# A change to a kernel

A Trainium2 kernel in raw Bass for eight cores. Each change is traced through the code before it is run; then its result is given, and at the end why.

## The reference

~~~python
import functools
import jax, jax.numpy as jnp
from jax import lax
import numpy as np
D_MODEL = 2048
BATCH = 4
SEQ = 2048
DEPTH = 1
DEC_BATCH = 128
DEC_SEQ = 8
PAST_LEN = 16384
PAGE_SIZE = 128
ATTN_WIDTH = D_MODEL // 2
CONV_CH = D_MODEL - ATTN_WIDTH
HEAD_DIM = 64
N_HEADS = ATTN_WIDTH // HEAD_DIM
N_KV_HEADS = max(1, N_HEADS // 4)
GROUP = N_HEADS // N_KV_HEADS
KV_WIDTH = N_KV_HEADS * HEAD_DIM
WINDOW = 128
BLOCK = 128
CONV_K = 3
D_FF = ((8 * D_MODEL // 3 + 255) // 256) * 256
IN_WIDTH = ATTN_WIDTH + 2 * KV_WIDTH + 3 * CONV_CH
SPLITS = [ATTN_WIDTH, ATTN_WIDTH + KV_WIDTH, ATTN_WIDTH + 2 * KV_WIDTH,
          ATTN_WIDTH + 2 * KV_WIDTH + CONV_CH, ATTN_WIDTH + 2 * KV_WIDTH + 2 * CONV_CH]
EPS = 1e-6
NEG = -1e30
kernel_name = "hymba_swa_sink_shortconv_convffn_step"
def _rmsnorm(x, g):
    xf = x.astype(jnp.float32)
    y = xf * lax.rsqrt(jnp.mean(xf * xf, axis=-1, keepdims=True) + EPS) * g.astype(jnp.float32)
    return y.astype(x.dtype)
def _alibi_slopes():
    h = jnp.arange(1, N_HEADS + 1, dtype=jnp.float32)
    return jnp.exp2(-8.0 * h / N_HEADS).reshape(N_KV_HEADS, GROUP)
def _sink_attend(q, k, v, dist, valid, sinks):
    s = jnp.einsum('...qkgd,...skd->...kgqs', q, k,
                   preferred_element_type=jnp.float32) * (HEAD_DIM ** -0.5)
    slopes = _alibi_slopes()[:, :, None, None]
    s = jnp.where(valid, s - slopes * dist, NEG)
    sink = sinks.astype(jnp.float32).reshape(N_KV_HEADS, GROUP)[:, :, None]
    m = jnp.maximum(jnp.max(s, axis=-1), sink)
    p = jnp.exp(s - m[..., None])
    denom = jnp.sum(p, axis=-1) + jnp.exp(sink - m)
    w = (p / denom[..., None]).astype(v.dtype)
    return jnp.einsum('...kgqs,...skd->...qkgd', w, v)
def _attend_prompt(q, k, v, sinks):
    b, t = q.shape[:2]
    nb = t // BLOCK
    qb = q.reshape(b, nb, BLOCK, N_KV_HEADS, GROUP, HEAD_DIM)
    def with_prev(a):
        a = a.reshape(b, nb, BLOCK, N_KV_HEADS, HEAD_DIM)
        prev = jnp.concatenate([jnp.zeros_like(a[:, :1]), a[:, :-1]], axis=1)
        return jnp.concatenate([prev, a], axis=2)
    qi = jnp.arange(BLOCK)[:, None]
    kj = jnp.arange(2 * BLOCK)[None, :]
    dist = qi - kj + BLOCK
    key_pos = jnp.arange(nb)[:, None, None] * BLOCK + kj[None] - BLOCK
    valid = (dist >= 0) & (dist <= WINDOW) & (key_pos >= 0)
    out = _sink_attend(qb, with_prev(k), with_prev(v), dist.astype(jnp.float32),
                       valid[:, None, None], sinks)
    return out.reshape(b, t, ATTN_WIDTH)
def _attend_sample(q, k, v, sinks, k_buf, v_buf):
    b, t = q.shape[:2]
    kk = jnp.concatenate([k_buf.astype(k.dtype), k], axis=1)
    vv = jnp.concatenate([v_buf.astype(v.dtype), v], axis=1)
    qi = jnp.arange(t)[:, None]
    kj = jnp.arange(WINDOW + t)[None, :]
    dist = qi + WINDOW - kj
    valid = (dist >= 0) & (dist <= WINDOW)
    out = _sink_attend(q.reshape(b, t, N_KV_HEADS, GROUP, HEAD_DIM), kk, vv,
                       dist.astype(jnp.float32), valid, sinks)
    return out.reshape(b, t, ATTN_WIDTH)
def _causal_dwconv(u, prev, w):
    t = u.shape[1]
    ext = jnp.concatenate([prev.astype(u.dtype), u], axis=1)
    out = w[0] * ext[:, 0:t]
    for j in range(1, CONV_K):
        out = out + w[j] * ext[:, j:j + t]
    return out, ext[:, t:]
def _layer(x, attend_fn, conv_prev, ffn_prev, g_attn_norm, w_in, attn_sinks, conv_w,
           g_out_attn, g_out_conv, w_out, g_ffn_norm, w_gate, w_up, ffn_conv_w, ffn_conv_b, w_down):
    b, t, _ = x.shape
    h = _rmsnorm(x, g_attn_norm)
    q, k, v, gate_b, gate_c, u_in = jnp.split(h @ w_in, SPLITS, axis=-1)
    k = k.reshape(b, t, N_KV_HEADS, HEAD_DIM)
    v = v.reshape(b, t, N_KV_HEADS, HEAD_DIM)
    attn = attend_fn(q, k, v, attn_sinks)
    conv_out, conv_state = _causal_dwconv(gate_c * u_in, conv_prev, conv_w)
    sconv = gate_b * conv_out
    mixed = jnp.concatenate([_rmsnorm(attn, g_out_attn), _rmsnorm(sconv, g_out_conv)], axis=-1)
    x = x + mixed @ w_out
    h = _rmsnorm(x, g_ffn_norm)
    a, ffn_state = _causal_dwconv(h @ w_gate, ffn_prev, ffn_conv_w)
    x = x + (jax.nn.silu(a + ffn_conv_b) * (h @ w_up)) @ w_down
    return x, k, v, conv_state, ffn_state
def setup_inputs(seed: int = 0) -> dict:
    key = jax.random.key(seed)
    ks = jax.random.split(key, 24)
    f32 = jnp.float32
    nrm = lambda k, shape, s=1.0: (jax.random.normal(k, shape, f32) * s).astype(f32)
    gain = lambda k, shape: 1.0 + 0.02 * jax.random.normal(k, shape, f32)
    return {
        "x_prompt": nrm(ks[0], (BATCH, SEQ, D_MODEL)),
        "x_sample": nrm(ks[1], (DEC_BATCH, DEC_SEQ, D_MODEL)),
        "cache_k_window": nrm(ks[2], (DEPTH, DEC_BATCH, WINDOW, N_KV_HEADS, HEAD_DIM)),
        "cache_v_window": nrm(ks[3], (DEPTH, DEC_BATCH, WINDOW, N_KV_HEADS, HEAD_DIM)),
        "state_conv": nrm(ks[4], (DEPTH, DEC_BATCH, CONV_K - 1, CONV_CH)),
        "state_ffn_conv": nrm(ks[5], (DEPTH, DEC_BATCH, CONV_K - 1, D_FF)),
        "g_attn_norm": gain(ks[6], (DEPTH, D_MODEL)),
        "w_in": nrm(ks[7], (DEPTH, D_MODEL, IN_WIDTH), D_MODEL ** -0.5),
        "attn_sinks": nrm(ks[8], (DEPTH, N_HEADS), 0.5),
        "conv_w": nrm(ks[9], (DEPTH, CONV_K, CONV_CH), CONV_K ** -0.5),
        "g_out_attn": gain(ks[10], (DEPTH, ATTN_WIDTH)),
        "g_out_conv": gain(ks[11], (DEPTH, CONV_CH)),
        "w_out": nrm(ks[12], (DEPTH, D_MODEL, D_MODEL), D_MODEL ** -0.5),
        "g_ffn_norm": gain(ks[13], (DEPTH, D_MODEL)),
        "w_gate": nrm(ks[14], (DEPTH, D_MODEL, D_FF), D_MODEL ** -0.5),
        "w_up": nrm(ks[15], (DEPTH, D_MODEL, D_FF), D_MODEL ** -0.5),
        "ffn_conv_w": nrm(ks[16], (DEPTH, CONV_K, D_FF), CONV_K ** -0.5),
        "ffn_conv_b": nrm(ks[17], (DEPTH, D_FF), 0.01),
        "w_down": nrm(ks[18], (DEPTH, D_FF, D_MODEL), D_FF ** -0.5),
        "g_final": gain(ks[19], (D_MODEL,)),
    }
def reference(x_prompt, x_sample, cache_k_window, cache_v_window, state_conv, state_ffn_conv,
              g_attn_norm, w_in, attn_sinks, conv_w, g_out_attn, g_out_conv, w_out,
              g_ffn_norm, w_gate, w_up, ffn_conv_w, ffn_conv_b, w_down, g_final):
    yp, ys = x_prompt, x_sample
    bp = x_prompt.shape[0]
    kwp, vwp, cvp, ffp = [], [], [], []
    kws, vws, cvs, ffs = [], [], [], []
    for l in range(DEPTH):
        w = (g_attn_norm[l], w_in[l], attn_sinks[l], conv_w[l], g_out_attn[l], g_out_conv[l],
             w_out[l], g_ffn_norm[l], w_gate[l], w_up[l], ffn_conv_w[l], ffn_conv_b[l], w_down[l])
        conv0 = jnp.zeros((bp, CONV_K - 1, CONV_CH), yp.dtype)
        ffn0 = jnp.zeros((bp, CONV_K - 1, D_FF), yp.dtype)
        yp, kp, vp, cp, fp = _layer(yp, _attend_prompt, conv0, ffn0, *w)
        kwp.append(kp[:, -WINDOW:])
        vwp.append(vp[:, -WINDOW:])
        cvp.append(cp)
        ffp.append(fp)
        att_s = functools.partial(_attend_sample, k_buf=cache_k_window[l], v_buf=cache_v_window[l])
        ys, k_s, v_s, c_s, f_s = _layer(ys, att_s, state_conv[l], state_ffn_conv[l], *w)
        kws.append(jnp.concatenate([cache_k_window[l].astype(k_s.dtype), k_s], axis=1)[:, -WINDOW:])
        vws.append(jnp.concatenate([cache_v_window[l].astype(v_s.dtype), v_s], axis=1)[:, -WINDOW:])
        cvs.append(c_s)
        ffs.append(f_s)
    y_prompt = _rmsnorm(yp, g_final)
    y_sample = _rmsnorm(ys, g_final)
    return (y_prompt, y_sample,
            jnp.stack(kwp), jnp.stack(vwp), jnp.stack(cvp), jnp.stack(ffp),
            jnp.stack(kws), jnp.stack(vws), jnp.stack(cvs), jnp.stack(ffs))
~~~

## The kernel

This version passes the check below. Parts that the changes do not touch are left out, as marked.

~~~python
import numpy as np
from contextlib import ExitStack
import concourse.bass as bass
import concourse.mybir as mybir
from concourse.bass_utils import run_bass_kernel_spmd
F32 = mybir.dt.float32
BF16 = mybir.dt.bfloat16
F16 = mybir.dt.float16
ALU = mybir.AluOpType
AF = mybir.ActivationFunctionType
AX = mybir.AxisListType
_ESZ = {F32: 4, BF16: 2, F16: 2}
D = 2048
DFF = 5632
NFF = 44
NT = 1282
NC = 1154
# ... lines 18 to 20 left out
class _Op:
    __slots__ = ("eng", "fn", "deps", "dmadeps", "sig", "semval", "dma", "dsem", "dval", "prev_same_sem", "vc")
class Tracker:
    CE = ("pe", "act", "dve", "pool")
    def __init__(self, nc, es, same_engine_sync=True, nq=12):
# ... lines 26 to 33 left out
        self.csem = {e: es.enter_context(nc.semaphore("s_" + e)) for e in self.CE}
        self.nq = nq
        self.qsem = {q: [es.enter_context(nc.semaphore(f"q_{q}{i}")) for i in range(nq)] for q in ("sp", "pool")}
# ... lines 37 to 47 left out
        ps, pn = pat[0]
# ... lines 49 to 67 left out
    def add(self, eng, fn, reads, writes, dma=None):
        op = _Op()
        op.eng = eng
        op.fn = fn
        op.dma = dma
# ... lines 73 to 149 left out
    def emit(self):
# ... lines 151 to 162 left out
        for op in self.ops:
# ... lines 164 to 170 left out
            if op.dma is not None and op.prev_same_sem is not None:
# ... lines 172 to 185 left out
        for q in self.qsem:
            for slot in range(self.nq):
                j = self.qlast[q][slot]
                if j is not None:
                    p = self.ops[j]
                    wait("sp", p.dsem, p.dval)
        return cnt
    def dma(self, q, out, in_, after=(), wr=()):
        eo = self.eobj[q]
        return self.add(q, lambda: eo.dma_start(out=out, in_=in_), [in_, *after], [out, *wr], dma=q)
    def mm(self, out, lhsT, rhs, start=True, stop=True, skip=False):
        nc = self.nc
        kw = {"skip_group_check": True} if skip else {}
        return self.add("pe", lambda: nc.tensor.matmul(out, lhsT, rhs, start=start, stop=stop, **kw), [lhsT, rhs], [out])
# ... lines 200 to 202 left out
    def act(self, out, in_, func, bias=None, scale=1.0, accum_out=None):
# ... lines 204 to 213 left out
        wr = [out]
# ... lines 215 to 218 left out
    def tt(self, eng, out, in0, in1, op):
        eo = self.eobj[eng]
        return self.add(eng, lambda: eo.tensor_tensor(out=out, in0=in0, in1=in1, op=op), [in0, in1], [out])
    def ts(self, eng, out, in0, s1, s2, op0, op1=None):
# ... lines 223 to 232 left out
    def stt(self, eng, out, in0, scalar, in1, op0, op1):
        eo = self.eobj[eng]
        rd = [in0, in1]
        if not isinstance(scalar, (int, float)):
            rd.append(scalar)
        return self.add(eng, lambda: eo.scalar_tensor_tensor(out=out, in0=in0, scalar=scalar, in1=in1, op0=op0, op1=op1), rd, [out])
    def copy(self, eng, out, in_):
        if eng == "act":
            nc = self.nc
            return self.add("act", lambda: nc.scalar.copy(out=out, in_=in_), [in_], [out])
        eo = self.eobj[eng]
        return self.add(eng, lambda: eo.tensor_copy(out=out, in_=in_), [in_], [out])
# ... lines 245 to 253 left out
V_GA, V_GF, V_GOC, V_CW, V_FW, V_FB, V_GN, V_N = 0, 16, 32, 40, 64, 196, 240, 256
C_BO = V_N
C_BP = C_BO + 16
C_BN = C_BP + 16
# ... lines 258 to 266 left out
C_GA = C_SH + 16
# ... lines 268 to 271 left out
O_ONE = 1024
O_ST = O_ONE + 512
O_C = O_ST + 768
O_GOA = O_C + 4 * (C_N - V_N)
O_BC = O_GOA + 4096
O_WR = 11776
O_P = O_WR + 32768
O_Z = O_P + 74864
assert O_BC + 2688 <= O_WR and O_C + 9472 <= O_WR
TX = [(0, 386), (386, 770), (770, 1282)]
# ... lines 282 to 284 left out
WINS = 18
TW = (289, 288)
# ... lines 287 to 299 stand in the diff
    with ExitStack() as es:
        T = Tracker(nc, es, same_engine_sync=same_engine_sync)
        def DI(name, shape):
# ... lines 303 to 305 left out
        def DO(name, shape):
            t = nc.dram_tensor(name, list(shape), F32, kind="ExternalOutput")
            T.dram.add(t.name)
            return t.ap()
        xt_d = [DI(f"xt{i}", (128, 16, b - a)) for i, (a, b) in enumerate(TX)]
        xw_d = [DI(f"xw{t}", (16, 128, 2 * TW[t])) for t in range(2)]
        ck_d = DI("ck", (16, 120, 256))
        cv_d = DI("cv", (16, 120, 256))
# ... lines 314 to 316 left out
        sft_d = DI("sft", (128, NFF * 32))
# ... lines 318 to 322 left out
        x2_d = nc.dram_tensor("x2s", [16, 128, NC], F32).ap()
        ac_d = nc.dram_tensor("acs", [16, 128, 7 * 576], F16).ap()
        T.dram.update([x2_d.tensor.name, ac_d.tensor.name])
        cf_d = DI("cf", (128, C_N))
# ... lines 327 to 332 stand in the diff
        ffp_d = DO("ffp", (128, NFF * 2))
        ffs_d = DO("ffs", (128, NFF * 32))
        kws_d = DO("kws", (16, 120, 256))
        vws_d = DO("vws", (16, 120, 256))
        arena = es.enter_context(nc.sbuf_tensor("arena", [128, ARENA_BYTES // 4], F32))
        psall = es.enter_context(nc.psum_tensor("psb", [128, 4096], F32))
        psb = [psall[:, 512 * i:512 * i + 512] for i in range(8)]
        def V(off, shape, dt=F32):
# ... lines 341 to 363 left out
        onesf = V(O_ONE, [128])
# ... lines 365 to 367 left out
        def col(o):
            return cfv(o, 1)
# ... lines 370 to 377 left out
        epsc = small[:, 28:29]
# ... lines 379 to 382 left out
        ehp = small[:, 112:128]
        EhO = small[:, 128:136].bitcast(BF16)
# ... lines 385 to 390 stand in the diff
        vtm = V(o, [11, 260], BF16); o += 5720
        QT = V(o, [4, NC], F16); o += 9232
# ... lines 393 to 395 left out
        mixedT = V(O_Z, [16, NC], F16)
# ... lines 397 to 416 left out
        rA = V(o, [NC]); o += 4616
        accB = V(o, [NC]); o += 4616
        O_M = o
        scT = V(o, [8, 32]); o += 1024
        cuk = V(o, [8, 34]); o += 1088
# ... lines 422 to 424 left out
        T.memset("dve", epsc, EPS)
        wslot = {}
        def wload(i):
# ... lines 428 to 434 stand in the diff
            T.dma("pool", dst.rearrange("p (a b) -> p a b", a=2), src.rearrange("p (a b) -> p a b", a=2), after=after)
        def wk(i, k, c, n=128):
            return wslot[i].rearrange("p (k c) -> p k c", k=16)[:, k, c * 128:c * 128 + n]
        st0 = [V(O_Z, [16, 386]), V(O_Z + 32768, [16, 384]), V(O_Z, [16, 512])]
        S4 = [V(O_Z + 57344, [4, b - a]) for a, b in TX]
        Sq = [V(O_Z + 57344 + 8192, [4, b - a]) for a, b in TX]
        def xload(t, after=()):
# ... lines 442 to 479 left out
        wput(1, WR4[1], win_d[1], after=[xq(0, 2)])
        wput(2, WR4[2], win_d[2], after=[xq(0, 3)])
        xload(1, after=[wslot[1][:, 0:1]])
        wput(3, WR4[3], win_d[3], after=[xq(1, 1)])
# ... lines 484 to 521 left out
        def flush(p):
            for f in p:
                f()
        p = [k_task(0, 0), k_task(1, 0)]
        xload(2, after=[xq(1, 3)])
# ... lines 527 to 831 left out
        def run(pr, dense, keep=2, hook=None):
# ... lines 833 to 897 left out
        def rB_calc(ti, bank):
            a, b = BT[ti]
            W = b - a
            T.mm(psb[bank][:, 0:W], onesf, accB[:, a:b])
            ln = lnt[:, 0:W]
            T.tt("dve", ln, psb[bank][:, 0:W], r1q[:, a + 2:b + 2], ALU.mult)
            T.act(ln, ln, AF.Ln, bias=epsc, scale=1.0 / 1024)
            T.act(ln, ln, AF.Exp, scale=-0.5)
            T.tt("dve", accB[:, a:b], ln, r1[:, a + 128:b + 128], ALU.mult)
# ... lines 907 to 918 left out
        def rA_calc():
# ... lines 920 to 925 left out
            T.act(rA[:, 1026:1154], ls, AF.Exp, scale=-0.5)
            T.copy("act", rA[:, 0:2], psb[6][:, 0:2])
            for hh in range(2):
# ... lines 929 to 1011 stand in the diff
        def hnorm(eng, t, q, k0=0, k1=8):
            W = TW[t]
            v = hq[t][:, q, k0:k1, 0:W]
            T.tt(eng, v, v, r2[t][:, q % 2, 0:W].unsqueeze(1).to_broadcast([128, k1 - k0, W]), ALU.mult)
        def hsum(t, o_, a_, b_, eng="dve"):
            W = TW[t]
# ... lines 1018 to 1029 stand in the diff
            S1 = A21 if inplace else S[:, 3]
            return [lambda: T.tt("dve", S[:, 0], A11, A21, ALU.subtract),
# ... lines 1032 to 1061 stand in the diff
                for it in [x for x in self.q if tag is None or x[3] == tag]:
# ... lines 1063 to 1118 stand in the diff
        aslot = [V(o_, [7, 576], F16) for o_ in A_OFF]
        bslt = [V(o_, [7, 576], F16) for o_ in B_OFF]
# ... lines 1121 to 1123 left out
        def wA(A, B, S, inplace):
            def f(name, k):
                if name == "P1":
                    return A[:, B[0] + k, 0:128]
                if name == "P2":
                    return A[:, B[1] + k, 0:128]
                if name == "P4":
                    return A[:, B[1] + k, 128:256]
                if name == "P5":
                    return A[:, B[0] + k, 128:256] if inplace else S[:, 3, k, :]
                return S[:, {"P6": 1, "P7": 0, "P3": 2}[name], k, :]
            return f
        nd = {"i": 0}
        def double(units, nk, hook, pre=None):
# ... lines 1138 to 1148 left out
                    hook(name, u, used)
        def gpost(kind, p, t):
# ... lines 1151 to 1157 stand in the diff
                for o_, s_, g_ in parts:
                    i0, i1 = ps[:, s_], None if tmp is None else tmp[:, s_]
                    if g_:
                        i0 = i0.rearrange("p (s t) -> p s t", s=16)
                        i1 = i1.rearrange("p (s t) -> p s t", s=16)
                    if tmp is None:
                        T.copy(eng, o_, i0)
                    else:
                        T.tt(eng, o_, i0, i1, ALU.add)
                return 0.4 * len(parts)
            def post(name, ps, u):
# ... lines 1169 to 1181 left out
                else:
                    put("act", 1, 0, ps[0], None)
# ... lines 1184 to 1194 stand in the diff
                T.act(c_, g_[:, 0:L], AF.Copy, scale=col(V_FW + f))
            def tail():
                T.act(c_, c_, AF.Silu, bias=col(V_FB + f))
                T.copy("act", ffpk[:, f, :], g_[:, 1024:1026])
                T.copy("act", keep[:, f, :].rearrange("p (s r) -> p s r", s=16), e_[:, :, 8:10])
            def t1_():
# ... lines 1201 to 1213 stand in the diff
                 u_[:, 1026:1154].rearrange("p (s t) -> p s t", s=16), ext(s_)[:, :, 0:8], ALU.mult)
        def asums(p):
            a = aslt(p)
            w = R3T if p in RND[3] else 576
            f = lambda o_, x_, y_: lambda: T.tt("dve", a[:, o_, 0:w], a[:, x_, 0:w], a[:, y_, 0:w], ALU.subtract)
            out = [f(4, 3, 1), f(1, 1, 0), f(5, 3, 1), f(6, 2, 5)]
# ... lines 1220 to 1266 stand in the diff
                return
            nk = len(RND[r])
            wput(("d", i), V(dpos(r, o_), [512 * nk], F16), wd_d[r][o_])
# ... lines 1270 to 1272 left out
        def dS(i):
            r, o_ = i // 8, i % 8
# ... lines 1275 to 1277 left out
        def dsums(i):
            n = len(RND[i // 8])
            return sums(dA(i), (0, n), n, dS(i), False)
# ... lines 1281 to 1313 stand in the diff
            p = RND[r][i]
            T.dma("sp", OPS[r][i].rearrange("p a b -> p (a b)"), ac_d[p], after=[("acs", 0, 1, p, p + 1)])
        for oc in range(2, 16):
# ... lines 1317 to 1326 stand in the diff
                sa, sb, sf = tD[0 if ix < 5 else 1][u]
                x11, x12, x21, x22 = [xrow[2 * o_ + c][:, h * 576 + 288 * t:h * 576 + 288 * t + 288] for c in range(2) for h in range(2)]
# ... lines 1329 to 1351 left out
        for i in range(24):
            r, o_ = i // 8, i % 8
# ... lines 1354 to 1362 left out
            units = [(wA(dA(i), (0, n), dS(i), False),
                      lambda q, k, t=t, ops=ops: ops[k][:, q, t * 288:t * 288 + 288], 288, dpost(i, o_, t)) for t in range(2)]
            double(units, n, ghook)
# ... lines 1366 to 1373 stand in the diff
                for x in range(5):
                    opload(2, x)
# ... lines 1376 to 1381 left out
            f()
        pc = [V(o_, [R3T]) for o_ in PC_OFF]
# ... lines 1384 to 1402 stand in the diff
                dst, src = {"P1": (x11, ps[0]), "P2": (x11, ps[1]), "P6": (x12, ps[0]), "P5": (x22, ps[2]),
                            "P7": (x22, ps[0]), "P3": (x12, ps[2]), "P4": (x21, ps[0])}[name]
# ... lines 1405 to 1411 stand in the diff
        for g in range(4):
            i = 24 + 2 * g
            if g < 3:
                bg.put(dsums(i + 2) + dsums(i + 3), 0.45, tag="D")
            units = [(wA(dA(i + u), (0, n3), dS(i + u), False), lambda q, k: bslt[k][:, q, 0:R3T], R3T, epost(i + u - 24))
# ... lines 1417 to 1440 stand in the diff
            ps = psb[2 + oc % 6][:, 0:R3W]
# ... lines 1442 to 1474 stand in the diff
    f32 = np.float32
    sl = np.exp2(-8.0 * np.arange(1, 17, dtype=f32) / 16.0).astype(f32)
# ... lines 1477 to 1484 left out
    for p in range(2):
        for hf in range(2):
            for g in range(4):
# ... lines 1488 to 1492 left out
                for t in range(2):
# ... lines 1494 to 1497 left out
                    for r in range(2):
                        s_ = r - 2
# ... lines 1500 to 1513 left out
def kernel(x_prompt, x_sample, cache_k_window, cache_v_window, state_conv, state_ffn_conv,
# ... lines 1515 to 1594 left out
        for i, (a0, a1) in enumerate(TX):
# ... lines 1596 to 1611 left out
    ffs = np.empty((1, 128, 2, DFF), f32)
# ... lines 1613 to 1619 stand in the diff
        vw = r["vw"].reshape(128, 2, 4, 64).transpose(1, 0, 2, 3).reshape(256, 4, 64)
        cvo = r["cvo"].reshape(128, 8, 34).transpose(2, 1, 0).reshape(34, 1024)
# ... lines 1622 to 1634 left out
~~~

## The check

Each version is built for the chip and then run in the instruction-level simulator with its race detector on. The run must end, and the outputs must be finite and agree with the reference within bounds. A version can fail by a data race, a semaphore race, a deadlock, NaN or inf, wrong values, a read of memory that it has not written, or a refusal by the build. The simulator fills memory that was never written with NaN and refuses most reads of bytes that still belong to an earlier tile. The race detector takes semaphore waits and drains, with what follows from them, as order. Queue order serves between TensorE's matmuls and transposes, except in the row-tile case below; on another engine it does not order a compute instruction's write after an earlier compute instruction's read, whatever the distance. It also counts as data races, when nothing orders them, two engines on one PSUM bank and 32-partition quadrant, reads included; two matmuls from different row tiles of one tiling mode into one bank and quadrant; and two Pool instructions in which different Q7 cores both read or both write the same 16 partitions, the cores being counted from each operand's start partition. A wait on an engine's compute instruction covers its earlier compute instructions. Most reads of SBUF or PSUM bytes last written under another tensor's name are refused, padding included.

## Change 1, to the kernel above

~~~diff
--- before.py
+++ after.py
@@ -287,13 +287,13 @@
 R3T = 432
 O_KP = ARENA_BYTES - 5984
 O_TL = 204944
-WR4D = O_WR
+RWB = 2312
 O_H2 = O_Z + 36928
 A_OFF = [O_P + 12288, O_P + 20352, O_P + 65248, 188816, 196880]
 B_OFF = [O_H2 + i * 8064 for i in range(4)] + [O_WR + 24576, O_P + 28416]
 X_OFF = [O_C + i * 4608 for i in range(2)] + [O_P + 37600 + i * 4608 for i in range(6)] + [O_Z + i * 4608 for i in range(8)]
 PC_OFF = [A_OFF[0] + 6144, A_OFF[1] + 6144, A_OFF[2] + 6144, A_OFF[2] + 7872, A_OFF[3] + 6144, A_OFF[4] + 6144, O_TL + 6144]
-TA = ((0, 577), (289, 866))
+TA = ((0, 289), (578, 866))
 RND = (tuple(range(16, 21)), (21, 0, 1, 2, 3, 4), tuple(range(5, 10)), tuple(range(10, 16)))
 def build_nc(same_engine_sync=True):
     nc = bass.Bass("TRN2", target_bir_lowering=False)
@@ -327,6 +327,7 @@
         cb_d = DI("cb", (128, B_N))
         goa_d = DI("goa", (1024,))
         yt_d = DO("yt", (16, 128, 1152))
+        yz_d = DO("yz", (16, 128, 2 * (576 - R3T)))
         kw_d = DO("kw", (128, 512))
         vw_d = DO("vw", (128, 512))
         cvo_d = DO("cvo", (128, 8 * 34))
@@ -385,6 +386,7 @@
         EhP = small[:, 136:144].bitcast(BF16)
         lnA = small[:, 144:153]
         WR4 = [V(O_WR + i * 8192, [4096], F16) for i in range(4)]
+        WR5 = V(O_P + 24576, [4096], F16)
         hT = V(O_P, [16, NT], F16)
         o = O_P + 41024
         KT = V(o, [2, NT], F16); o += 5128
@@ -428,7 +430,7 @@
             if i >= WINS + 8:
                 return
             src = win_d[i] if i < WINS else wout_d[i - WINS]
-            dst = WR4[i % 4] if i < WINS + 4 else V(O_P + (i - WINS - 4) * 8192, [4096], F16)
+            dst = WR4[i % 4] if i < WINS + 4 else WR5 if i == WINS + 4 else WR4[(i - 1) % 4]
             wput(i, dst, src)
         def wput(i, dst, src, after=()):
             wslot[i] = dst
@@ -929,83 +931,89 @@
                 for j in range(4):
                     T.mm(psb[4 + hh][:, j * 128:(j + 1) * 128], onesf, dgs[hh * 4 + j])
                 T.copy("dve" if hh else "act", rA[:, 2 + hh * 512:514 + hh * 512], psb[4 + hh][:, :])
+        WOU = [(0, 0), (1, 0), (2, 0)] + [u for i in range(5) for u in ((i, 1), (i + 3, 0))] + [(5, 1), (6, 1), (7, 1)]
+        ROWS = [(2 * s_ + e_, t_) for s_, t_ in WOU for e_ in range(2)]
+        XE = [O_P + 51328 + i * RWB for i in range(4)] + [O_H2 + 28432 + i * RWB for i in range(3)]
+        XM = [O_P + 12288 + i * RWB for i in range(5)]
+        XH = [O_P + i * RWB for i in range(5)]
+        XL = [O_H2 + 18560 + i * RWB for i in range(4)] + [O_P + 65248 + i * RWB for i in range(4)]
+        RB = XE + XH + XM + XL + XM + XL[0:2]
+        xi = {"i": 0}
+        def xbuf(i):
+            w = TW[ROWS[i][1]]
+            return V(RB[i], [2, w])
+        def xwload():
+            i = xi["i"]
+            if i < 32:
+                xi["i"] += 1
+                oc, t = ROWS[i]
+                T.dma("sp", xbuf(i).rearrange("p h c -> p (h c)"), xw_d[t][oc])
+        def mixn(eng, k0, k1, r, a, b):
+            m = mixedT[:, k0:k1, a:b]
+            T.tt(eng, m, m, r[:, a:b].unsqueeze(1).to_broadcast([128, k1 - k0, b - a]), ALU.mult)
         def hookB(left):
             assert left >= -4, left
             rA_calc()
             rB_calc(0, 6)
             rB_calc(1, 7)
-            mixn("pool", 0, 4, rA, 0, 289)
-            mixn("pool", 4, 8, rA, 0, 289)
-            mixn("dve", 8, 10, accB, 0, 289)
+            mixn("pool", 0, 2, rA, 0, 578)
+            mixn("dve", 2, 5, rA, 0, 578)
             for _ in range(7):
-                xwload(0)
+                xwload()
         def hookC(left):
-            mixn("dve", 10, 13, accB, 0, 289)
+            mixn("dve", 5, 8, rA, 0, 578)
         def hookD(left):
-            mixn("dve", 13, 16, accB, 0, 289)
-        def mixn(eng, k0, k1, r, a, b):
-            m = mixedT[:, k0:k1, a:b]
-            T.tt(eng, m, m, r[:, a:b].unsqueeze(1).to_broadcast([128, k1 - k0, b - a]), ALU.mult)
-        xA = [V(O_P + 51328 + i * 2312, [2, 289]) for i in range(4)]
-        xB = [V(O_P + 65248 + i * 2312, [2, 289]) for i in range(4)]
-        xK = [V(O_H2 + 28432 + i * 2312, [2, 289]) for i in range(3)]
-        xL = [V(O_H2 + 18560 + i * 2312, [2, 289]) for i in range(4)]
-        xst = [(xA + xK + xL + xB), (xB + xL + xK)]
+            mixn("dve", 8, 11, accB, 0, 578)
         acc2 = [V(O_KP + i * 2320, [2, 290]) for i in range(2)]
         sqw = [V(O_C + i * 2320, [2, 290]) for i in range(2)]
         r2 = [V(O_C + 4640 + i * 2320, [2, 290]) for i in range(2)]
         hq = [V(o_, [7, 8, w_], F16) for o_, w_ in ((O_P + 32768, 290), (O_H2, 288))]
-        OCS = [list(range(16)), [0, 1, 8, 9, 10, 11, 2, 3, 4, 5, 6, 7, 12, 13, 14, 15]]
-        xi = {0: 0, 1: 0}
-        def xbuf(t, i):
-            return xst[t][i % len(xst[t])][:, :, 0:TW[t]]
-        def xwload(t):
-            i = xi[t]
-            if i < 16:
-                xi[t] += 1
-                oc = OCS[t][i]
-                T.dma("sp", xbuf(t, i), xw_d[t][oc].rearrange("p (h c) -> p h c", h=2))
         run(1, bdense(range(4, 8)), keep=5, hook=[lambda left: rA_pre(), hookB, hookC, hookD])
-        for i in range(WINS + 4, WINS + 8):
-            wload(i)
-        for _ in range(4):
-            xwload(0)
+        wload(WINS + 4)
+        for _ in range(10):
+            xwload()
         T.memset("pool", hq[0][:, 0:4, :, 289:290], 0.0)
         def pair(b, W):
             return psall[:, b * 512:b * 512 + 1024].rearrange("p (h c) -> p h c", h=2)[:, :, 0:W]
-        def wo_mm(i, t, oc, h, k0, k1):
+        def wbank(i):
+            return 2 * ((i + 2) % 4)
+        def wload_o(s_):
+            if s_ < 8:
+                wload(WINS + s_)
+            else:
+                gload(s_ - 8)
+        def wo_mm(i, h, k0, k1):
+            oc, t = ROWS[i]
             a = TA[t][h]
             W = TW[t]
             for k in range(k0, k1):
-                T.mm(psb[2 * (i % 4) + h][:, 0:W], wk(WINS + oc // 2, k, oc % 2), mixedT[:, k, a:a + W],
+                T.mm(psb[wbank(i) + h][:, 0:W], wk(WINS + oc // 2, k, oc % 2), mixedT[:, k, a:a + W],
                      start=(k == 0), stop=(k == 15))
-        def wo_post(i, t, oc):
+        last2 = [None, None]
+        def wo_post(i):
+            oc, t = ROWS[i]
             W = TW[t]
-            x2 = xbuf(t, i)
-            T.tt("dve", x2, pair(2 * (i % 4), W), x2, ALU.add)
+            x2 = xbuf(i)
+            T.tt("dve", x2, pair(wbank(i), W), x2, ALU.add)
             T.act(hq[t][:, 2 * (oc // 8):2 * (oc // 8) + 2, oc % 8, 0:W], x2, AF.Copy, scale=col(V_GF + oc))
-            if i == 0:
+            if oc == 0:
                 T.act(acc2[t][:, :, 0:W], x2, AF.Square)
             else:
                 sq = sqw[i % 2][:, :, 0:W]
                 T.act(sq, x2, AF.Square)
-                if i < 15:
+                if oc < 15:
                     T.tt("pool", acc2[t][:, :, 0:W], acc2[t][:, :, 0:W], sq, ALU.add)
-            a, a1 = TA[t]
+                else:
+                    last2[t] = sq
+            a = TA[t][0]
             o0 = oc * NC
-            T.dma("sp", x2_d[oc].rearrange("p (h c) -> p h c", h=2)[:, :, a:a + W], x2,
-                  wr=[("x2s", 0, 1, o0 + a, o0 + a + W), ("x2s", 0, 1, o0 + a1, o0 + a1 + W)])
-            if t == 0 and i < 5:
-                xwload(0)
-            elif t == 0 and i >= 12:
-                xwload(1)
-            if t == 1:
-                xwload(1)
+            T.dma("sp", x2_d[oc][:, a:a + 2 * W], x2.rearrange("p h c -> p (h c)"), wr=[("x2s", 0, 1, o0 + a, o0 + a + 2 * W)])
+            xwload()
         def r2_calc(t, b):
             W = TW[t]
             for h in range(2):
                 T.mm(psb[b + h][:, 0:W], onesf, acc2[t][:, h, 0:W], start=True, stop=False)
-                T.mm(psb[b + h][:, 0:W], onesf, sqw[1][:, h, 0:W], start=False, stop=True)
+                T.mm(psb[b + h][:, 0:W], onesf, last2[t][:, h, :], start=False, stop=True)
             r = r2[t][:, :, 0:W]
             T.act(r, pair(b, W), AF.Ln, bias=epsc, scale=1.0 / D)
             T.act(r, r, AF.Exp, scale=-0.5)
@@ -1018,12 +1026,17 @@
             f = lambda q: hq[t][:, q].rearrange("p a b -> p (a b)")
             T.tt(eng, f(o_), f(a_), f(b_), ALU.subtract)
         def hprep(t):
-            return [lambda: hnorm("dve", t, 0), lambda: hnorm("pool", t, 2), lambda: hnorm("dve", t, 1), lambda: hnorm("dve", t, 3),
-                    lambda: hsum(t, 4, 3, 1), lambda: hsum(t, 1, 1, 0), lambda: hsum(t, 5, 3, 1), lambda: hsum(t, 6, 2, 5)]
+            def hn(q):
+                if q == 2:
+                    return [lambda k=k: hnorm("pool", t, 2, k, k + 4) for k in (0, 4)]
+                return [lambda k=k: hnorm("dve", t, q, k, k + 4) for k in (0, 4)]
+            a, b = hn(0), hn(2)
+            return [a[0], b[0], a[1], b[1]] + hn(1) + hn(3) + [
+                lambda: hsum(t, 4, 3, 1), lambda: hsum(t, 1, 1, 0), lambda: hsum(t, 5, 3, 1), lambda: hsum(t, 6, 2, 5)]
         GW = [wg_d, wu_d]
         def gload(j):
             if j < 44:
-                wput(("g", j), WR4[(WINS + j) % 4], GW[j % 2][j // 2])
+                wput(("g", j), WR4[1] if j == 0 else WR5 if j == 1 else WR4[j % 4], GW[j % 2][j // 2])
         def sums(A, B, nk, S, inplace):
             A11, A12, A21, A22 = (A[:, B[0]:B[0] + nk, 0:128], A[:, B[1]:B[1] + nk, 0:128],
                                   A[:, B[0]:B[0] + nk, 128:256], A[:, B[1]:B[1] + nk, 128:256])
@@ -1032,30 +1045,40 @@
                     lambda: T.tt("dve", S1, A21, A22, ALU.add),
                     lambda: T.tt("dve", S[:, 1], S1, A11, ALU.subtract),
                     lambda: T.tt("dve", S[:, 2], A12, S[:, 1], ALU.subtract)]
-        SG = [V(O_P + i * 6144, [3, 8, 128], F16) for i in range(2)]
+        SG = [V(O_P + 6144 * i, [3, 8, 128], F16) for i in range(4)]
         def gA(j):
             return wslot[("g", j)].rearrange("p (k c) -> p k c", k=16)
+        def sgi(j):
+            return j if j < 4 else j % 2
         def gsums(j):
-            return sums(gA(j), (0, 8), 8, SG[j % 2], True) if j < 44 else []
+            return sums(gA(j), (0, 8), 8, SG[sgi(j)], True) if j < 44 else []
         class BG:
             def __init__(self, rate):
                 self.q = []
                 self.now = 0
                 self.credit = 0.0
                 self.rate = rate
+                self.done = {}
             def put(self, fns, cost, delay=0, tag=None, front=False):
-                items = [[self.now + delay, cost, f, tag] for f in fns]
+                items = [[self.now + delay, cost, f, tag, 0] for f in fns]
                 self.q = items + self.q if front else self.q + items
+            def chain(self, fns, tag):
+                self.q += [[self.now, c_, f, tag, g_] for f, c_, g_ in fns]
             def tick(self, used=0.0):
                 self.now += 1
                 self.credit = min(self.credit + self.rate - used, 1.0)
                 while self.credit > 0:
+                    held = set()
                     for n_, it in enumerate(self.q):
-                        if it[0] <= self.now:
+                        if it[3] in held:
+                            continue
+                        if it[0] <= self.now and self.done.get(it[3], -9) + it[4] <= self.now:
                             self.q.pop(n_)
                             self.credit -= it[1]
+                            self.done[it[3]] = self.now
                             it[2]()
                             break
+                        held.add(it[3])
                     else:
                         return
             def flush(self, tag=None):
@@ -1063,56 +1086,44 @@
                     self.q.remove(it)
                     it[2]()
         bg = BG(0.8)
-        for i in range(4):
-            bg.put([lambda: mixn("pool", 0, 4, rA, 289, 577)] if i == 0 else
-                   [lambda: mixn("pool", 4, 8, rA, 289, 577)] if i == 1 else
-                   [lambda: mixn("pool", 0, 4, rA, 866, 1154)] if i == 2 else
-                   [lambda: mixn("pool", 4, 8, rA, 866, 1154)], 1.0)
-        for k in (8, 12):
-            for a, b in ((289, 577), (866, 1154)):
-                bg.put([lambda k=k, a=a, b=b: mixn("dve", k, k + 4, accB, a, b)], 1.3)
-        mixn("dve", 0, 4, rA, 577, 866)
-        mixn("dve", 4, 8, rA, 577, 866)
-        for i, oc in enumerate(OCS[0][0:4]):
-            if i == 3:
-                rB_calc(2, 7)
-                mixn("dve", 8, 11, accB, 577, 866)
-                mixn("dve", 11, 14, accB, 577, 866)
-                mixn("pool", 14, 16, accB, 577, 866)
-            wo_mm(i, 0, oc, 0, 0, 16)
-        for i, oc in enumerate(OCS[0][0:4]):
-            wo_mm(i, 0, oc, 1, 0, 8)
-        for i, oc in enumerate(OCS[0][0:4]):
-            wo_mm(i, 0, oc, 1, 8, 16)
-            wo_post(i, 0, oc)
-        for t in range(2):
-            for i, oc in enumerate(OCS[t]):
-                if t == 0 and i < 4:
-                    continue
-                for h in range(2):
-                    wo_mm(i, t, oc, h, 0, 16)
-                if t == 1 and i == 1:
-                    r2_calc(0, 2 * ((i + 1) % 4))
-                    bg.put(hprep(0), 1.8)
-                wo_post(i, t, oc)
-                bg.tick()
-                bg.tick()
-                bg.tick()
-                if t == 0 and i == 6:
-                    T.dma("sp", cvo_d, cuk.rearrange("p a b -> p (a b)"))
-                if t == 0 and i == 15:
-                    bg.flush()
-                if t == 1:
-                    if i in (1, 7, 9, 11):
-                        gload((1, 7, 9, 11).index(i))
-                    if i == 12:
-                        bg.put(gsums(0), 0.65)
-                    if i == 14:
-                        bg.put(gsums(1), 0.65)
+        mixn("dve", 11, 14, accB, 0, 578)
+        mixn("pool", 14, 16, accB, 0, 578)
+        for i in range(3):
+            for h in range(2):
+                wo_mm(i, h, 0, 8)
+        rB_calc(2, wbank(3))
+        for k in range(0, 6, 2):
+            mixn("pool", k, k + 2, rA, 578, 1154)
+        for i in range(3):
+            for h in range(2):
+                wo_mm(i, h, 8, 16)
+            wo_post(i)
+        for k in range(6, 16, 2):
+            bg.put([lambda k=k: mixn("dve", k, k + 2, rA if k < 8 else accB, 578, 1154)], 0.6)
+        for i in range(3, 32):
+            oc, t = ROWS[i]
+            for h in range(2):
+                wo_mm(i, h, 0, 16)
+                if i == 26 and h == 0:
+                    r2_calc(0, wbank(i + 2))
+                    bg.put(hprep(0), 0.6)
+            wo_post(i)
+            bg.tick()
+            bg.tick()
+            if i == 5:
+                bg.flush()
+            if t == 1 and oc % 2 == 1:
+                wload_o(oc // 2 + 5)
+            if i == 8:
+                T.dma("sp", cvo_d, cuk.rearrange("p a b -> p (a b)"))
+            if i == 22:
+                bg.put(gsums(0), 0.6)
+            if i == 28:
+                bg.put(gsums(1), 0.4)
         bg.flush()
-        ge = [V(O_Z + c * 4752, [1188]) for c in range(2)]
-        cs = [V(O_Z + 9504 + c * 4752, [1188]) for c in range(2)]
-        upb = [V(O_Z + 19008 + c * 4616, [NC]) for c in range(2)]
+        ges = [[V(x, [1188]) for x in (A_OFF[3], A_OFF[3] + 4752)], [V(O_Z + c * 4752, [1188]) for c in range(2)]]
+        css = [[V(x, [1188]) for x in (A_OFF[3] + 9504, A_OFF[2])], [V(O_Z + 9504 + c * 4752, [1188]) for c in range(2)]]
+        upbs = [[V(x, [NC]) for x in (O_P + 70000, O_C)], [V(O_Z + 19008 + c * 4616, [NC]) for c in range(2)]]
         tG = [[V(O_Z + 28240 + (u * 3 + i) * 1156, [289]) for i in range(3)] for u in range(2)]
         keep = V(O_KP, [NFF, 32])
         ffpk = V(O_KP + NFF * 128, [NFF, 2])
@@ -1151,7 +1162,7 @@
             W = TW[t]
             def put(eng, c, h, ps, tmp):
                 a = TA[t][h]
-                dst = ge[c] if kind == 0 else upb[c]
+                dst = ges[p != 1][c] if kind == 0 else upbs[p != 1][c]
                 parts = [(dst[:, a:a + W], slice(0, W), None)]
                 if kind == 0 and t == 1 and h == 1:
                     parts = [(dst[:, 866:1026], slice(0, 160), None), (ext(dst)[:, :, 2:10], slice(160, 288), 16)]
@@ -1184,11 +1195,11 @@
                 return 0.0
             return post
         def gunit(j, t):
-            return (wA(gA(j), (0, 8), SG[j % 2], True), lambda q, k: hq[t][:, q, k, 0:TW[t]], TW[t], gpost(j % 2, j // 2, t))
+            return (wA(gA(j), (0, 8), SG[sgi(j)], True), lambda q, k: hq[t][:, q, k, 0:TW[t]], TW[t], gpost(j % 2, j // 2, t))
         def conv(p, c):
             f = 2 * p + c
             L = 1184
-            g_, c_ = ge[c], cs[c][:, 0:L]
+            g_, c_ = ges[p != 1][c], css[p != 1][c][:, 0:L]
             e_ = ext(g_)
             def head():
                 T.copy("act", e_[:, :, 0:2], keep[:, f, :].rearrange("p (s r) -> p s r", s=16))
@@ -1201,13 +1212,12 @@
                 T.stt("dve", c_, g_[:, 1:L + 1], col(V_FW + NFF + f), c_, ALU.mult, ALU.add)
             def t2_():
                 T.stt("dve", c_, g_[:, 2:L + 2], col(V_FW + 2 * NFF + f), c_, ALU.mult, ALU.add)
-                tail()
-            return [head, t1_, t2_]
+            return [(head, 0.01, 0), (t1_, 1.3, 2), (t2_, 1.3, 0), (tail, 0.01, 2)]
         def aslt(p):
             return bslt[0] if p == 21 else aslot[p % 5]
         def gate_mul(p, c):
             a = aslt(p)
-            u_, s_ = upb[c], cs[c]
+            u_, s_ = upbs[p != 1][c], css[p != 1][c]
             T.tt("pool", a[:, 2 * c, :], u_[:, 2:578], s_[:, 0:576], ALU.mult)
             T.tt("pool", a[:, 2 * c + 1, 0:448], u_[:, 578:1026], s_[:, 576:1024], ALU.mult)
             T.tt("pool", a[:, 2 * c + 1, 448:576].rearrange("p (s t) -> p s t", s=16),
@@ -1220,47 +1230,47 @@
             if p < 16:
                 out.append(lambda: T.dma("sp", ac_d[p], a.rearrange("p a b -> p (a b)"), wr=[("acs", 0, 1, p, p + 1)]))
             return out
-        bg = BG(0.8)
         def ghook(name, u, used):
             bg.tick(used)
         def hook0(name, u, used):
+            if (name, u) == ("P2", 0):
+                r2_calc(1, 2)
             if (name, u) == ("P6", 1):
-                r2_calc(1, 2)
-                for f, q in zip(hprep(1), (0, 2, 11, 3, 4, 1, 5, 6)):
-                    bg.put([f], 1.5, tag=q)
+                bg.put(hprep(1), 0.75, tag="h1")
             bg.tick(used)
-        def pre1(q):
-            for x in {0: (0,), 2: (2,), 5: (11, 3, 4, 1, 5), 1: (), 4: (), 3: (), 6: (6,)}[q]:
-                bg.flush(x)
-        bg.rate = 1.0
-        double([gunit(0, 0), gunit(1, 0)], 8, hook0)
-        T.dma("sp", keep.rearrange("p a b -> p (a b)"), sft_d)
-        T.dma("sp", kws_d, ck_d)
-        T.dma("sp", vws_d, cv_d)
-        double([gunit(0, 1), gunit(1, 1)], 8, ghook, pre1)
-        bg.flush()
-        bg.rate = 0.8
-        gload(4)
-        gload(5)
-        bg.put(gsums(2), 0.65, tag="S2")
-        bg.put(gsums(3), 0.65, tag="S3")
-        bg.put(conv(0, 0), 1.3, tag=("c", 0, 0))
-        bg.put(conv(0, 1), 1.3, tag=("c", 0, 1))
-        bg.flush("S2")
         def after_up(p):
             bg.flush(("c", p, 0))
             bg.flush(("c", p, 1))
             gate_mul(p, 0)
             gate_mul(p, 1)
             bg.put(asums(p), 0.36, delay=8, tag=("T", p))
+        bg.rate = 1.2
+        bg.put(gsums(2), 0.75, tag="S")
+        bg.put(gsums(3), 0.75, tag="S", delay=6)
+        double([gunit(0, 0), gunit(1, 0)], 8, hook0)
+        bg.flush("S")
+        T.dma("sp", keep.rearrange("p a b -> p (a b)"), sft_d)
+        double([gunit(2, 0), gunit(3, 0)], 8, ghook)
+        bg.flush("h1")
+        T.dma("sp", kws_d, ck_d)
+        T.dma("sp", vws_d, cv_d)
+        bg.rate = 0.9
+        double([gunit(0, 1), gunit(1, 1)], 8, ghook)
+        gload(5)
+        bg.put(gsums(4), 0.65, tag="S4")
+        bg.chain(conv(0, 0), ("c", 0, 0))
+        bg.chain(conv(0, 1), ("c", 0, 1))
+        double([gunit(2, 1), gunit(3, 1)], 8, ghook)
+        bg.flush("S4")
         after_up(0)
-        drd = [[WR4D + i * 6144 for i in range(4)], WR4D + 24576]
+        bg.chain(conv(1, 0), ("c", 1, 0))
+        bg.chain(conv(1, 1), ("c", 1, 1))
+        gload(6)
+        gload(7)
+        bg.rate = 0.8
         def dpos(r, o_):
-            if r == 3:
-                return ([WR4D + (i + 2) % 4 * 6144 for i in range(4)] + A_OFF[0:4])[o_]
-            if r == 0 and o_ < 2:
-                return WR4D + (18432, 24576)[o_]
-            return WR4D + 6144 * ((8 * r + o_ - 2) % 4)
+            i = 8 * r + o_
+            return A_OFF[i - 28] if i >= 28 else O_WR + 6144 * (i % 4)
         def dload(i):
             r, o_ = i // 8, i % 8
             if r > 3:
@@ -1281,33 +1291,39 @@
         xrow = [V(o_, [1152]) for o_ in X_OFF]
         def x2load(oc):
             T.dma("sp", xrow[oc], x2_d[oc, :, 2:NC], after=[("x2s", 0, 1, oc * NC, (oc + 1) * NC)])
-        for p in range(1, 22):
+        for p in range(2, 22):
             for kind in range(2):
                 j = 2 * p + kind
-                if kind == 0:
+                if kind == 0 and p > 2:
                     bg.flush(("c", p - 1, 0))
                 def hook(name, u, used, p=p, kind=kind, j=j):
                     bg.tick(used)
-                    if kind == 0 and (name, u) == ("P6", 1):
+                    if kind == 0 and p > 2 and (name, u) == ("P6", 1):
                         bg.flush(("c", p - 1, 1))
                 if j + 1 < 44:
-                    bg.put(gsums(j + 1), 0.65, tag="S%d" % (j + 1), front=True) if j + 1 > 3 else None
+                    bg.put(gsums(j + 1), 0.65, tag="S%d" % (j + 1), front=True)
                 elif j == 43:
                     bg.put(dsums(0), 0.4, tag="D0", front=True)
                 double([gunit(j, 0), gunit(j, 1)], 8, hook)
                 bg.flush("S%d" % (j + 1))
                 gload(j + 4)
+                if j == 4:
+                    after_up(1)
                 if kind == 0:
-                    bg.put(conv(p, 0), 1.3, tag=("c", p, 0))
-                    bg.put(conv(p, 1), 1.3, tag=("c", p, 1))
+                    bg.chain(conv(p, 0), ("c", p, 0))
+                    bg.chain(conv(p, 1), ("c", p, 1))
                 else:
                     after_up(p)
+                if j == 38:
+                    x2load(0)
+                    x2load(1)
                 if j == 40:
                     dload(0)
                 if j == 41:
                     dload(1)
-                    x2load(0)
-                    x2load(1)
+                if j == 42:
+                    dload(2)
+                    dload(3)
         bg.flush("D0")
         OPS = [[aslot[p % 5] for p in RND[0]], bslt, aslot, bslt]
         def opload(r, i):
@@ -1317,10 +1333,6 @@
             x2load(oc)
         T.dma("sp", ffp_d, ffpk.rearrange("p a b -> p (a b)"))
         T.dma("sp", ffs_d, keep.rearrange("p a b -> p (a b)"))
-        for i in (1, 2, 3):
-            opload(1, i)
-        dload(2)
-        dload(3)
         tD = [[[V(o2 + (u * 3 + i) * 1152, [288]) for i in range(3)] for u in range(2)] for o2 in (B_OFF[5], O_TL)]
         def dpost(ix, o_, t):
             def post(name, ps, u):
@@ -1366,8 +1378,9 @@
             bg.flush("D")
             if i + 4 < 28:
                 dload(i + 4)
-            if i == 1:
-                opload(1, 4)
+            if i == 2:
+                for x in (1, 2, 3, 4):
+                    opload(1, x)
             if i == 4:
                 opload(1, 5)
             if i == 7:
@@ -1384,19 +1397,24 @@
         a3, r3, sq3 = pc[0:2], pc[2:4], pc[4:7]
         n3 = len(RND[3])
         sqi = {"i": 0}
-        def sq_acc(x, acc, first, eng, W):
+        last3 = [None, None]
+        def sq_acc(x, h, first, last):
             if first:
-                T.act(acc[:, 0:W], x, AF.Square)
+                T.act(a3[h], x, AF.Square)
                 return
-            s_ = sq3[sqi["i"] % 3][:, 0:W]
+            s_ = sq3[sqi["i"] % 3]
             sqi["i"] += 1
             T.act(s_, x, AF.Square)
-            T.tt(eng, acc[:, 0:W], acc[:, 0:W], s_, ALU.add)
-        def fin_calc(bank, acc, out, W):
-            ps = psb[bank][:, 0:W]
-            T.mm(ps, onesf, acc[:, 0:W])
-            T.act(out[:, 0:W], ps, AF.Ln, bias=epsc, scale=1.0 / D)
-            T.act(out[:, 0:W], out[:, 0:W], AF.Exp, scale=-0.5)
+            if last:
+                last3[h] = s_
+            else:
+                T.tt("pool", a3[h], a3[h], s_, ALU.add)
+        def fin_calc(bank, acc, last, tmp, out):
+            ps = psb[bank][:, 0:acc.shape[1]]
+            T.mm(ps, onesf, acc, start=True, stop=False)
+            T.mm(ps, onesf, last, start=False, stop=True)
+            T.act(tmp, ps, AF.Ln, bias=epsc, scale=1.0 / D)
+            T.act(out, tmp, AF.Exp, scale=-0.5)
         def epost(o_):
             def post(name, ps, u):
                 x11, x12, x21, x22 = [xrow[2 * o_ + c][:, h * 576:h * 576 + R3T] for c in range(2) for h in range(2)]
@@ -1405,7 +1423,7 @@
                 T.tt("dve", dst, src, dst, ALU.add)
                 if name in ("P2", "P7", "P3", "P4"):
                     h = 0 if name in ("P2", "P4") else 1
-                    sq_acc(dst, a3[h], o_ == 0 and name in ("P2", "P7"), "pool", R3T)
+                    sq_acc(dst, h, o_ == 0 and name in ("P2", "P7"), o_ == 7 and name in ("P3", "P4"))
                 return 0.55
             return post
         bg.rate = 0.9
@@ -1417,24 +1435,23 @@
                      for u in range(2)]
             double(units, n3, ghook)
             bg.flush("D")
-        fin_calc(0, a3[0], r3[0], R3T)
-        fin_calc(1, a3[1], r3[1], R3T)
         R3W = 2 * (576 - R3T)
-        tail = []
+        fin_calc(1, a3[1], last3[1], r3[1], r3[1])
+        rps = psb[0][:, 0:R3T]
         def rowt(oc):
             return xrow[oc].rearrange("p (h c) -> p h c", h=2)[:, :, R3T:576]
         def fin0(oc):
-            for h in range(2):
-                x3 = xrow[oc][:, h * 576:h * 576 + R3T]
-                if h == 0:
-                    T.stt("dve", x3, x3, col(V_GN + oc), r3[h], ALU.mult, ALU.mult)
-                else:
-                    T.act(x3, x3, AF.Copy, scale=col(V_GN + oc))
-                    T.tt("pool", x3, x3, r3[h], ALU.mult)
+            x3 = xrow[oc][:, 0:R3T]
+            T.stt("dve", x3, x3, col(V_GN + oc), rps, ALU.mult, ALU.mult)
+            x3 = xrow[oc][:, 576:576 + R3T]
+            T.act(x3, x3, AF.Copy, scale=col(V_GN + oc))
+            T.tt("pool", x3, x3, r3[1], ALU.mult)
             T.dma("sp", yt_d[oc].rearrange("p (h c) -> p h c", h=2)[:, :, 0:R3T],
                   xrow[oc].rearrange("p (h c) -> p h c", h=2)[:, :, 0:R3T])
-        last = None
-        accT = pc[0]
+        accT = a3[1][:, 0:R3W]
+        sqT = [x[:, 0:R3W] for x in (r3[0], sq3[0], sq3[1], sq3[2])]
+        def h2(ap):
+            return ap.rearrange("p (h c) -> p h c", h=2)
         for oc in range(16):
             A = dA(24 + oc // 2)
             c0 = (oc % 2) * 128
@@ -1442,33 +1459,28 @@
             for k in range(2 * n3):
                 kh, kk = k // n3, k % n3
                 T.mm(ps, A[:, k, c0:c0 + 128], bslt[kk][:, 2 * kh:2 * kh + 2, R3T:576], start=(k == 0), stop=(k == 2 * n3 - 1))
+            if oc == 0:
+                fin_calc(0, a3[0], last3[0], r3[0], rps)
             x3 = rowt(oc)
-            T.tt("dve", x3, ps.rearrange("p (h c) -> p h c", h=2), x3, ALU.add)
+            T.tt("dve", x3, h2(ps), x3, ALU.add)
             if oc == 0:
-                T.act(accT[:, 0:R3W].rearrange("p (h c) -> p h c", h=2), x3, AF.Square)
+                T.act(h2(accT), x3, AF.Square)
             else:
-                s_ = sq3[oc % 3][:, 0:R3W]
-                T.act(s_.rearrange("p (h c) -> p h c", h=2), x3, AF.Square)
+                s_ = sqT[oc % 4]
+                T.act(h2(s_), x3, AF.Square)
                 if oc < 15:
-                    T.tt("dve", accT[:, 0:R3W], accT[:, 0:R3W], s_, ALU.add)
-                else:
-                    last = s_
+                    T.tt("pool", accT, accT, s_, ALU.add)
             fin0(oc)
-        ps = psb[0][:, 0:R3W]
-        T.mm(ps, onesf, accT[:, 0:R3W], start=True, stop=False)
-        T.mm(ps, onesf, last, start=False, stop=True)
-        rT = pc[1][:, 0:R3W]
-        T.act(rT, ps, AF.Ln, bias=epsc, scale=1.0 / D)
-        T.act(rT, rT, AF.Exp, scale=-0.5)
-        rTv = rT.rearrange("p (h c) -> p h c", h=2)
+        rT = psb[1][:, 0:R3W]
+        fin_calc(1, accT, s_, a3[0][:, 0:R3W], rT)
+        zb = [V((O_P if i < 10 else A_OFF[4] - 10 * 1152) + i * 1152, [R3W]) for i in range(16)]
         for oc in range(16):
-            x3 = rowt(oc)
             if oc % 8 in (2, 5, 7):
-                T.act(x3, x3, AF.Copy, scale=col(V_GN + oc))
-                T.tt("pool", x3, x3, rTv, ALU.mult)
+                T.act(h2(zb[oc]), rowt(oc), AF.Copy, scale=col(V_GN + oc))
+                T.tt("dve", zb[oc], zb[oc], rT, ALU.mult)
             else:
-                T.stt("dve", x3, x3, col(V_GN + oc), rTv, ALU.mult, ALU.mult)
-            T.dma("sp", yt_d[oc].rearrange("p (h c) -> p h c", h=2)[:, :, R3T:576], x3)
+                T.stt("dve", h2(zb[oc]), rowt(oc), col(V_GN + oc), h2(rT), ALU.mult, ALU.mult)
+            T.dma("sp", yz_d[oc], zb[oc])
         T.emit()
     return nc
 def _tables(half):
@@ -1613,7 +1625,9 @@
     for c in range(8):
         b, half = c // 2, c % 2
         r = R[c]
-        y = r["yt"].reshape(D, 1152).T
+        yt = r["yt"].reshape(D, 2, 576).copy()
+        yt[:, :, R3T:] = r["yz"].reshape(D, 2, 576 - R3T)
+        y = yt.reshape(D, 1152).T
         y_prompt[b, half * 1024:(half + 1) * 1024] = y[0:1024]
         y_sample[16 * c:16 * (c + 1)] = y[1024:].reshape(16, 8, D)
         kw = r["kw"].reshape(2, 64, 2, 256).transpose(3, 2, 0, 1).reshape(256, 4, 64)
~~~

### Trace

1. The diff in order.
 - Constants: `TA` becomes contiguous halves, `RWB = 2312`, and `WR4D` goes.
 - `yz_d` is a new output, and `WR5` sits at O_P+24576.
 - `wload` sends items from WINS+4 on to `WR5` or `WR4`.
 - The hooks use new mixn ranges. `ROWS`, `XE`, `XH`, `XM`, `XL`, `RB`, `xbuf` and `xwload` replace `xst` and `OCS`.
 - The wo loop covers 32 rows on banks `wbank(i)`. `last2`, `wload_o` and a chunked `hprep` are new.
 - `gload` slots change, `SG` has four buffers, and `BG` gains `chain` and `done`.
 - `ges`, `css` and `upbs` are two sets. The first two gate pairs are reordered, and the `dpos` and `dload` positions change.
 - The end uses `fin_calc` with PSUM outputs, `last3`, `sqT` and `zb`, and the host merges `yz`.

2. Geometry. O_P = 44544, O_Z = 119408, O_H2 = 156336. With W = 289 the t=0 halves are 0..289 and 289..578. With W = 288 the t=1 halves are 578..866 and 866..1154. All 1154 columns are covered. Gate output for t=1, h=1 still writes 866..1026 and then the sixteen sample groups. The host code that fills `xw` is left out, so whether it follows `TA` is not decided here.

3. Row order. `WOU` gives (0,0),(1,0),(2,0),(0,1),(3,0),(1,1),(4,0),(2,1),(5,0),(3,1),(6,0),(4,1),(7,0),(5,1),(6,1),(7,1). That is 16 units and 32 rows. Row 12 is (oc 8, t 0), row 25 is (oc 15, t 0), and row 31 is (oc 15, t 1).

4. Are the weight slots free at each load? WINS = 18, so items 18 to 21 sit in WR4[2], [3], [0], [1], and item 22 sits in WR5.
 - After unit (0,1), item 23 goes to WR4[22%4 = 2], the finished slot of item 18.
 - After (1,1), item 24 goes to [3]. After (2,1), item 25 goes to [0].
 - After (3,1), `gload(0)` takes WR4[1]. After (4,1), `gload(1)` takes WR5.
 - The last three units admit gate items 2, 3 and 4 into [2], [3] and [0].
 Each slot's last user precedes its load, so this closes.

5. Banks. `wbank` gives 4, 6, 0, 2 for rows 0 to 3. `rB_calc(2, wbank(3))` uses bank 2 before row 3. `r2_calc(0, wbank(28))` uses banks 4 and 5 while row 26 is on banks 0 and 1. Row 24, the earlier user of 4 and 5, has had its post issued. No double use appears.

6. Count of residual buffers: XE 4+3 = 7, XH 5, XM 5, XL 4+4 = 8, XM 5, XL[0:2] 2, a total of 32. The index map follows:
 - rows 0..6 use XE, rows 7..11 use XH, and rows 12..16 use XM;
 - rows 17..24 use XL, rows 25..29 use XM again, and rows 30 and 31 use XL[0] and XL[1].

7. When is each row loaded relative to its use? `hookB` runs `for _ in range(7): xwload()`, so xi = 7. After `run`, `for _ in range(10): xwload()` makes xi = 17. Each `wo_post(i)` ends with an unconditional `xwload()`, whose only guard is `if i < 32`. Therefore post i loads row 17+i.
 - First trip: post 0 loads row 17 into XL[0], its first use as a residual buffer.
 - Post 7 loads row 24 into XL[7].
 - Post 8 loads row 25 into RB[25] = XM[0] = O_P+12288.
 Is XM[0] free then? Row 12 owns it: RB[12] = XM[0], filled by the ten early loads. Row 12's data is first read in `wo_post(12)` by `T.tt("dve", x2, pair(wbank(i), W), x2, ALU.add)`. That call is issued four posts later.

8. Does some line hold the load back? `xwload` calls `T.dma` at once and passes no later item in `after`. The tracker takes operations in the order in which they are added. At best it makes the DMA follow earlier accesses of these bytes, and post 12 has not been added. A dependency can make post 12 follow the new DMA, but cannot bring back the old row. BG does not carry these loads either. Nothing closes the question.

9. Middle and last trips.
 - At post 12, x2 becomes the row 12 matmul plus row 25's x, that is oc 15's input in place of oc 8's. The widths are both 289.
 - Posts 9 to 12 likewise load rows 26 to 29 over rows 13 to 16. For row 14 the newcomer is row 27 in XM[2].
 - Post 13 loads row 30 into XL[0], still needed by row 17, and post 14 loads row 31 into XL[1], needed by row 18.
 - When row 25 is reached, its buffer holds the x2 that post 12 left in place, so its residual is wrong too.
 Seven buffers are affected, spoiling rows 12 to 18 and rows 25 to 31. The data are unit-size residuals. They feed `x2_d`, `hq` and the norm sum, so the outputs shift by order one. All stay finite, since every byte read was written.

10. Could something else stop the run sooner?
 - SG[0..3] cover O_P to O_P+24576. WR5 ends at O_P+32768, where hq[0] begins. hq[0] takes 32480 bytes and ends at O_P+65248, where XL's second half begins; that half ends at 74496, under 74864.
 - XE's first four lie in hq[0] q 4 to 6, past the 18560 bytes of q 0 to 3. hq[1] q 0 to 3 end at O_H2+18432, below XL at 18560.
 - `gsums(0)` at row 22 writes SG[0] over XH, done by row 11. `gsums(1)` writes SG[1], ending at O_P+12288 exactly, just below XM, so it does not touch rows 25 to 29.

11. New operand forms. `fin_calc` has ScalarE write fp32 into PSUM, which the Trainium skill's PSUM page allows (4-byte dtypes). `fin0` and the last loop give VectorE a single PSUM tensor input each. `rps` is in bank 0 and `rT` in bank 1, while the oc matmuls use banks 2 to 7. `zb` is multiplied by `rT` on VectorE, not on Pool. These close.

12. Gate order. p=1 uses set 0, every other p uses set 1, and the four SG buffers remain until both t halves of items 0 to 3 have run. The in-place A21 sum is computed once per item. No fault appears in the printed part, though the body of `double` is left out.

13. Weighing. The premature reload of XM and XL is certain on every schedule, since issue order alone replaces the data. It raises neither race nor NaN when the tracker orders the overlaps. The forecast is finite outputs that disagree with the reference, beginning with the residual of row 12.

Verdict before the run: it gives wrong values (chance of passing: 4 in 100).

### Result

The version gave wrong values.

~~~text
output 0 (4, 2048, 2048): relative error 5.857e-01 (under 2e-2 is asked for); farthest at (2, 70, 1283): 2.92566180229187 for -2.1113197803497314
output 1 (128, 8, 2048): relative error 6.130e-01 (under 2e-2 is asked for); farthest at (68, 5, 616): 2.570380449295044 for -2.1385860443115234
output 2 (1, 4, 128, 4, 64): relative error 2.924e-04 (under 2e-2 is asked for); farthest at (0, 0, 11, 3, 18): -2.4276950359344482 for -2.42637300491333
output 3 (1, 4, 128, 4, 64): relative error 2.942e-04 (under 2e-2 is asked for); farthest at (0, 3, 77, 0, 6): -0.13932190835475922 for -0.14062750339508057
output 4 (1, 4, 2, 1024): relative error 4.169e-04 (under 2e-2 is asked for); farthest at (0, 0, 0, 701): 1.46755051612854 for 1.464774250984192
output 5 (1, 4, 2, 5632): relative error 5.945e-01 (under 2e-2 is asked for); farthest at (0, 2, 1, 2806): 0.5989006757736206 for 3.1621172428131104
output 6 (1, 128, 128, 4, 64): relative error 7.340e-05 (under 2e-2 is asked for); farthest at (0, 4, 124, 0, 5): 0.8964393734931946 for 0.8978036046028137
output 7 (1, 128, 128, 4, 64): relative error 7.348e-05 (under 2e-2 is asked for); farthest at (0, 27, 127, 3, 6): 0.491775780916214 for 0.49031150341033936
output 8 (1, 128, 2, 1024): relative error 4.159e-04 (under 2e-2 is asked for); farthest at (0, 33, 1, 217): 7.585868835449219 for 7.590014934539795
output 9 (1, 128, 2, 5632): relative error 5.819e-01 (under 2e-2 is asked for); farthest at (0, 112, 1, 4293): 2.6614577770233154 for -0.29258260130882263
~~~

## Trying a fix

Steps 7 to 9 found this fault: from post 8, `wo_post` refills buffers of rows 12 to 18 too early, giving outputs 0, 1, 5 and 9 relative errors of 0.58 to 0.61. A repair must pause refills over posts 8 to 11, so row 25 follows post 12 and row 30 post 17.

~~~diff
--- before.py
+++ after.py
@@ -1009,5 +1009,6 @@
             o0 = oc * NC
             T.dma("sp", x2_d[oc][:, a:a + 2 * W], x2.rearrange("p h c -> p (h c)"), wr=[("x2s", 0, 1, o0 + a, o0 + a + 2 * W)])
-            xwload()
+            if i < 8 or i >= 12:
+                xwload()
         def r2_calc(t, b):
             W = TW[t]
~~~

Posts 0 to 7 load rows 17 to 24; posts 12 to 18 load rows 25 to 31, each into the buffer whose row that post has just read and stored. All 32 rows are loaded, and every load precedes its row. The tracker orders each refill after the store. The remaining risk is a second fault hidden by the wrong residuals, such as `r2_calc(1, 2)` moved inside the left-out `double`; the printed part shows none. Chance of passing: 86 in 100.

The patched version passed the check.

The run confirms that holding loads over posts 8 to 11 repairs the failing version; it was not run on a chip. The fault is cured, since posts 12 to 18 each load into the buffer just used, and no semaphore wait is written in. Rows 25 to 31 give up four posts of lead, which the shared buffers never allowed. The left-out body of `double` gave no failure here. The try's "A repair must pause refills over posts 8 to 11" is too strict. With six early loads after `run` in place of ten, post i would load row 13+i, and row 25 would likewise follow post 12 and row 30 post 17; that version was not run.

## Why change 1 failed

Dependencies order accesses as issued. That rule, from the kernel's tracker, decides the case: it can make row 12's read follow row 25's load, but cannot bring back row 12's input. The issue order itself was wrong, and a chip would compute the same wrong sums.

Before the change, `t == 0 and i >= 12` in `wo_post`, with one load a post from there on, held the t=1 loads back until the earlier row of each buffer was done.

The trace in hindsight. Steps 6 to 9 decided it: the index map against the load count. Recounted, the 32 entries, the seven buffers and the affected rows hold.

Step 12 is false in "the four SG buffers remain until both t halves of items 0 to 3 have run": `gsums(4)`, which writes `SG[0]`, is queued before `double([gunit(2, 1), gunit(3, 1)], 8, ghook)`; item 0 is finished by then, so no harm follows.

The host filling of `xw`, left open in step 2, is cleared by the patched version, which differs from the failing one only in when rows are loaded.

To carry over. When a prefetch list reuses buffers, compute for each reused entry the post that issues its load and the post that last reads the earlier owner; a tracker that orders accesses as issued does not correct a load issued too early.
